# A change to a kernel

A Trainium2 kernel in raw Bass. Each change is traced through the code before it is run; then its result is given, and at the end why.

## The inputs

From the reference program:

~~~python
D_MODEL = 1024
BATCH = 1
SEQ = 1024
DEPTH = 2
CTX_LEN = 256
GRID_W = 64
N_MIXERS = 3
ROPE_BASE = 10000.0
EPS = 1e-6
BLOCK = 128
A_HEADS = 16
A_KV_HEADS = 4
A_GROUP = A_HEADS // A_KV_HEADS
A_HEAD_DIM = D_MODEL // A_HEADS
A_WIDTH = A_HEADS * A_HEAD_DIM
A_KV_WIDTH = A_KV_HEADS * A_HEAD_DIM
A_IN = 2 * A_WIDTH + 2 * A_KV_WIDTH
WINDOW = 128
B_HEADS = 16
B_NOPE = 64
B_ROPE = 32
B_V = 64
B_Q_LORA = D_MODEL // 2
B_KV_LORA = D_MODEL // 4
B_WIDTH = B_HEADS * B_V
B_IN = B_Q_LORA + B_KV_LORA + B_ROPE + B_WIDTH
C_INNER = 2 * D_MODEL
C_HEAD_DIM = 64
C_HEADS = C_INNER // C_HEAD_DIM
C_GROUPS = 4
C_HPG = C_HEADS // C_GROUPS
C_STATE = 128
C_CONV_K = 3
C_CHUNK = 128
C_CONV_DIM = C_INNER + 2 * C_GROUPS * C_STATE
C_IN = C_INNER + C_CONV_DIM + 2 * C_HEADS
DT_MIN = 1e-3
DT_MAX = 1e-1
F32 = jnp.float32
PLE_DIM = 256
RET_HEADS = 4
RET_HEAD_DIM = 128
SB_HEADS = 4
SB_HEAD_DIM = 128
RET_WIDTH = RET_HEADS * RET_HEAD_DIM
SB_WIDTH = SB_HEADS * SB_HEAD_DIM
def setup_inputs(seed=0):
    out = dict(first_inputs(seed))
    for name, value in second_inputs(seed + 1).items():
        if name != "x":
            out[name + "_2"] = value
    return out
def setup_inputs(seed=0):
    import zlib
    import numpy as np
    out = dict(_drawn_inputs(seed))
    spreads = {}
    factors = {'ctx': 3.677,
     'ada_b': 6.358,
     'norm_g': 8.0,
     'a_sink': 8.0,
     'b_q_norm': 8.0,
     'b_w_uq': 3.401,
     'b_kv_norm': 8.0,
     'rwkv_w1_2': 21.515,
     'rwkv_w2_2': 8.0,
     'rwkv_a0_2': 4.103,
     'rwkv_a1_2': 3.935,
     'rwkv_a2_2': 3.957,
     'rwkv_lnx_bias_2': 8.0}
    for name, (base, spread) in spreads.items():
        noise = np.random.default_rng([zlib.crc32(name.encode()), seed]).standard_normal(out[name].shape)
        drawn = base * np.exp(spread * noise) if base else spread * noise
        out[name] = __import__('jax').numpy.asarray(drawn.astype(out[name].dtype))
    for name, factor in factors.items():
        out[name] = (out[name] * factor).astype(out[name].dtype)
    return out
~~~

## The kernel

This version passes the check below. Parts that the changes do not touch are left out, as marked.

~~~python
import math
from contextlib import ExitStack, contextmanager
import numpy as np
import concourse.bass as bass
from concourse import mybir
from concourse.alu_op_type import AluOpType as ALU
F32 = mybir.dt.float32
ACT = mybir.ActivationFunctionType
AX = mybir.AxisListType
P = 128
D = 1024
KD = D // P
CTX_TILES, X_TILES = 2, 8
ALL_TILES = CTX_TILES + X_TILES
BANK = 512
EPS = 1e-6
A_HEADS, A_KV, A_DIM = 16, 4, 64
A_KEYS_X = 3 * P + CTX_TILES * P
A_PADDED = ALL_TILES + 2
B_HEADS, B_NOPE, B_ROPE, B_V = 16, 64, 32, 64
B_QK = B_NOPE + B_ROPE
B_QL, B_KVL = 512, 256
B_KEYS = ALL_TILES * P
R_HEADS, R_DIM = 4, 128
W_HEADS, W_DIM, W_CHUNK = 16, 64, 64
LORA = 64
NEG = -1e30
def axial_tables(dim):
    n = X_TILES * P
    row = np.repeat(np.arange(n // 64), 64).astype(np.float32)
    col = (np.arange(n) % 64).astype(np.float32)
    nf = dim // 4
    inv = (np.float32(10000.0) ** (-np.arange(nf, dtype=np.float32) / np.float32(nf))).astype(np.float32)
# ... lines 34 to 38 left out
    return np.stack([cos, sin], 1).reshape(ALL_TILES, P, 2, dim)
def shape_constants():
    f = np.float32
    c = {"ident": np.eye(P, dtype=f), "rope_a": axial_tables(A_DIM), "rope_b": axial_tables(B_ROPE)}
    q, k = np.arange(P)[:, None], np.arange(P)[None, :]
    mask = np.zeros((X_TILES, P, A_KEYS_X), f)
    mask[:, :, 0:P] = np.where(k >= q, 0, NEG)
    mask[:, :, 2 * P:3 * P] = np.where(k <= q, 0, NEG)
# ... lines 47 to 50 left out
    inv = (f(10000.0) ** (-np.arange(half, dtype=f) / f(half))).astype(f)
    ang = np.arange(X_TILES * P, dtype=f)[:, None] * inv
    c["rope_r"] = np.stack([np.concatenate([np.cos(ang)] * 2, -1),
                            np.concatenate([-np.sin(ang), np.sin(ang)], -1)], 1).astype(f).reshape(X_TILES, P, 2, R_DIM)
    lg = np.log((1.0 - 2.0 ** (-5.0 - np.arange(R_HEADS, dtype=f))).astype(f)).astype(f)
    t = np.arange(P, dtype=f)
    diff = t[:, None] - t[None, :]
    intra = np.where(diff[None] >= 0, np.exp(np.maximum(diff, 0)[None] * lg[:, None, None]), 0).astype(f)
    scale = f(R_DIM ** -0.5)
    c["intra"] = np.ascontiguousarray(intra.transpose(2, 0, 1)) * scale
    c["decay_qk"] = np.stack([np.exp((t + 1)[:, None] * lg), np.exp((P - 1 - t)[:, None] * lg) * scale], 1).astype(f)
# ... lines 62 to 78 stand in the diff
    p, k = columns.shape
    return columns.unsqueeze(2).broadcast_to([p, k, n])
def heads_of(table, heads):
    p, d = table.shape
    return table.unsqueeze(1).broadcast_to([p, heads, d])
@contextmanager
def stage(nc):
    with nc.cleanup_on_exit():
        yield
    nc.all_engine_barrier()
def hold(eng, sem, value):
    eng.wait_ge(sem, value)
    eng.nop(nofuse=True)
def one_table(act):
    act.preload_act_table_set("natural_log_exp_and_others")
class Steps:
    def __init__(self, eng, sem, per, i=0, before=0):
        self.eng, self.sem, self.per, self.round, self.base, self.n = eng, sem, per, i, i * per + before, 0
        self.signalled = None
    def did(self, instruction, signal=None):
        instruction.then_inc(self.sem if signal is None else signal, 1)
        self.n += signal is None
        self.signalled = signal
    def settle(self):
        if self.signalled is None:
            self.eng.wait_ge(self.sem, self.base + self.n)
        else:
            self.eng.wait_ge(self.signalled, self.round + 1)
    def end(self):
        assert self.n == self.per, (self.n, self.per)
class Weights:
    def __init__(self, nc, mem, name, sources):
        self.sources = sources
        self.at = {n: mem.enter_context(nc.sbuf_tensor(f"{name}_{n}", shape, F32)) for n, (shape, _) in sources.items()}
        self.arrived = {n: nc.alloc_semaphore(f"{name}_{n}_in") for n in sources}
    def load(self, sp):
        for n, (shape, source) in self.sources.items():
            sp.dma_start(self.at[n][:, :, :] if len(shape) == 3 else self.at[n][:, :, :, :], source).then_inc(self.arrived[n], 16)
class Front:
    def __init__(self, nc, mem, name, core, gain, shift, psum, one_row=False):
        self.gain, self.shift, self.psum = gain, shift, psum
        self.ident, self.eps = core.ident, core.eps
        self.per = 1 if shift is None else 2
# ... lines 122 to 146 left out
    def dve_columns(self, dve, i, used=None):
# ... lines 148 to 150 left out
        xT = self.psum.rearrange("p (k t) -> p k t", k=KD)
# ... lines 152 to 165 left out
class Core:
    def __init__(self, nc, mem):
        self.x = mem.enter_context(nc.sbuf_tensor("x_rows", [P, ALL_TILES, D], F32))
        self.ident = mem.enter_context(nc.sbuf_tensor("ident", [P, P], F32))[:, :]
        self.eps = mem.enter_context(nc.sbuf_tensor("eps", [P, 1], F32))
        self.psum = mem.enter_context(nc.psum_tensor("psum", [P, 8 * BANK], F32))
        self.gain = mem.enter_context(nc.sbuf_tensor("modulated_gain", [P, 2, 2, KD], F32))
        self.shift = mem.enter_context(nc.sbuf_tensor("modulated_shift", [P, 2, 2, KD], F32))
    def banks(self, first, n=1):
        return self.psum[:, first * BANK:(first + n) * BANK]
# ... lines 176 to 179 left out
def modulation(nc, core, a, rows_out):
    SLOTS, COLS = 6, BANK
    BLOCKS = 3 * D // COLS
    with ExitStack() as mem:
        sb = lambda name, shape: mem.enter_context(nc.sbuf_tensor(name, shape, F32))
# ... lines 185 to 188 left out
        rows = sb("ada_rows", [2, 2, 3 * D])
# ... lines 190 to 193 left out
        act_step, dve_step, silu_made = (nc.alloc_semaphore(n) for n in ("cond_exp", "cond_steps", "cond_silu_made"))
# ... lines 195 to 259 left out
def rope(steps, u, cos, sin, out, tmp, nf):
# ... lines 261 to 263 left out
    uu, tt = halves(u), halves(tmp)
# ... lines 265 to 273 left out
        sb = lambda n, shape: mem.enter_context(nc.sbuf_tensor(f"{name}_{n}", shape, F32))
# ... lines 275 to 345 left out
def window_attention(nc, core, a, weights, load, kT, v, o, first, count, cond):
# ... lines 347 to 349 left out
    KT = KEYS // P
    SCALE = A_DIM ** -0.5
    H = A_HEADS
    with ExitStack() as mem:
        sb = lambda n, shape: mem.enter_context(nc.sbuf_tensor(f"{name}_{n}", shape, F32))
# ... lines 355 to 370 left out
        with nc.Block() as block:
# ... lines 372 to 467 left out
            def _(pe):
# ... lines 469 to 475 left out
                def attend(i, ahead):
# ... lines 477 to 484 left out
                    def scores(h):
# ... lines 486 to 493 left out
                        for t in range(CTX_TILES):
                            last = pe.matmul(keys[:, c:c + P], qT[:, h, :], kT[:, g, (t + 1) * P:(t + 2) * P], start=(c == 0 or c == BANK), stop=True,
                                             skip_group_check=True)
# ... lines 497 to 530 left out
def gate_and_project(nc, core, name, o, first, count, layer, cond, weights, load, gate_row):
    with ExitStack() as mem:
        sb = lambda n, shape: mem.enter_context(nc.sbuf_tensor(f"{name}_{n}", shape, F32))
# ... lines 534 to 537 left out
        gate_in, g_made, silu_made, og_made, ogT_made, ogT_read, y_made, y_steps = (
# ... lines 539 to 630 left out
def latent_projections(nc, core, a, weights, load, q_dram, k_dram, v_dram, first, count, cond):
    name = f"lp{cond}"
    QUERIES = not cond
    H = B_HEADS
    QB = B_QL // P if QUERIES else 0
    VB = B_KVL // P
    with ExitStack() as mem:
        sb = lambda n, shape: mem.enter_context(nc.sbuf_tensor(f"{name}_{n}", shape, F32))
# ... lines 639 to 644 left out
        qT, kT = sb("qT", [B_QK, H, P]), sb("kT", [B_QK, H, P])
# ... lines 646 to 806 left out
def latent_attention(nc, core, q_dram, k_dram, v_dram, o, prefetch):
    name = "la"
    H, K, QT = B_HEADS, B_KEYS, X_TILES
    KT = K // P
    SCALE = B_QK ** -0.5
    UNITS = 2 * QT
    CHUNKS = [(0, 4), (4, 8), (8, KT)]
    with ExitStack() as mem:
        sb = lambda n, shape: mem.enter_context(nc.sbuf_tensor(f"{name}_{n}", shape, F32))
        qT, kT, v = sb("qT", [B_QK, 2, QT * P]), sb("kT", [B_QK, 2, K]), sb("v", [P, 2, KT, 2 * B_V])
# ... lines 817 to 931 left out
def row_norm(nc, core, name, gain_row, store=None, prefetch=None):
    HALF = X_TILES // 2
    with ExitStack() as mem:
        sb = lambda n, shape: mem.enter_context(nc.sbuf_tensor(f"{name}_{n}", shape, F32))
# ... lines 936 to 969 left out
def retention(nc, core, a, weights, o):
    name = "ret"
    H, W = R_HEADS, R_HEADS * R_DIM
    cd = [float(np.exp(np.float32(P) * np.log(np.float32(1.0 - 2.0 ** (-5.0 - h))))) for h in range(H)]
    with ExitStack() as mem:
        sb = lambda n, shape: mem.enter_context(nc.sbuf_tensor(f"{name}_{n}", shape, F32))
        w, table = weights.at["w"], sb("table", [P, X_TILES, 2, R_DIM])
        intra, decay = sb("intra", [P, H, P]), sb("decay", [P, 2, H])
        norm_columns, gn_gain, gn_eps = sb("norm_columns", [P, KD]), sb("gn_gain", [P, W]), sb("gn_eps", [P, 1])
        heads = lambda n: sb(n, [P, H, R_DIM])
        q, k, q_dec, k_dec, v, tmp, silu, on = (heads(n) for n in ("q", "k", "q_dec", "k_dec", "v", "tmp", "silu", "on"))
        qT, kT, q_decT, sT, state = (heads(n) for n in ("qT", "kT", "q_decT", "sT", "state"))
# ... lines 982 to 988 left out
        bank = lambda n: core.banks(n).rearrange("p (h d) -> p h d", h=H)
# ... lines 990 to 1121 left out
def stick_projections(nc, core, a, o, qT, kT, v):
    name = "sp"
    H, W = R_HEADS, R_HEADS * R_DIM
    with ExitStack() as mem:
        sb = lambda n, shape: mem.enter_context(nc.sbuf_tensor(f"{name}_{n}", shape, F32))
# ... lines 1127 to 1129 left out
        norm_in, w_in, z_made, act_moved, qkT_made, qkT_moved = (
            nc.alloc_semaphore(f"{name}_{n}") for n in ("norm_in", "w_in", "z_made", "act_moved", "qkT_made", "qkT_moved"))
        x = lambda i: core.x[:, i + CTX_TILES, :]
        bank = lambda n: core.banks(n).rearrange("p (h d) -> p h d", h=H)
# ... lines 1134 to 1175 left out
                def transpose(i):
                    pe.wait_ge(act_moved, i * ACT_MOVES + 2)
                    pe.wait_ge(qkT_moved, i * 2)
                    for h in range(H):
                        pe.transpose(bank(6)[:, h, :], q[:, h, :], core.ident)
                        last = pe.transpose(bank(7)[:, h, :], k[:, h, :], core.ident)
                    last.then_inc(qkT_made, 1)
# ... lines 1183 to 1188 left out
def stick_breaking(nc, core, a, o, qT, kT, v):
    name = "sk"
    H, N = R_HEADS, X_TILES * P
    SCALE = R_DIM ** -0.5
    with ExitStack() as mem:
        sb = lambda n, shape: mem.enter_context(nc.sbuf_tensor(f"{name}_{n}", shape, F32))
# ... lines 1195 to 1211 left out
        with nc.Block() as block:
# ... lines 1213 to 1217 left out
            def _(act):
                one_table(act)
                with act.Fori(0, H) as h:
                    R = h * X_TILES
                    def softplus_part(n):
# ... lines 1223 to 1225 left out
                        sl = soft[:, n % 2, c0:]
# ... lines 1227 to 1241 left out
            def _(dve):
                dve.memset(ones[:, :], 1.0).then_inc(ones_made, 1)
                dve.wait_ge(masks_in, 32)
                with dve.Fori(0, H) as h:
                    R = h * X_TILES
# ... lines 1247 to 1295 left out
            def _(pe):
                pe.wait_ge(masks_in, 32)
                pe.wait_ge(ones_made, 1)
                with pe.Fori(0, H) as h:
                    R = h * X_TILES
# ... lines 1301 to 1306 left out
                    def after(n):
# ... lines 1308 to 1310 left out
                        for lo, hi in spans(c0):
# ... lines 1312 to 1314 left out
                            if more:
                                last = pe.matmul(after_banks[:, behind:hi], ones[:, :], l1_behind[:, n % 2, behind:hi], start=False, stop=True,
                                                 skip_group_check=True)
# ... lines 1318 to 1337 left out
def project_and_gate(nc, core, a, name, layer, o, weights, rows=None):
    PD = 2
    PB = BANK // (PD * P)
    with ExitStack() as mem:
        sb = lambda n, shape: mem.enter_context(nc.sbuf_tensor(f"{name}_{n}", shape, F32))
        wo, wg, wp = (weights.at[n] for n in ("wo", "wg", "wp"))
        p_rows, pT_all, pT = sb("p_rows", [P, X_TILES, PD * P]), sb("pT_all", [P, X_TILES, PD * P]), sb("pT", [P, PD, P])
        oT, xT, sig, add = sb("oT", [P, KD, P]), sb("xT", [P, KD, P]), sb("sig", [P, D]), sb("add", [P, D])
# ... lines 1346 to 1356 left out
        with nc.Block() as block:
# ... lines 1358 to 1429 left out
            def _(pe):
# ... lines 1431 to 1453 left out
                for t in range(X_TILES):
                    for k in range(PD):
                        at = (t % PB * PD + k) * P
# ... lines 1457 to 1476 left out
def rwkv_projections(nc, core, a, raw):
    name = "rp"
    STREAMS = 6
    LO = LORA
    R, K, V, G, W, A = range(STREAMS)
    ORDER = (W, A, K, R, V, G)
    OUTPUTS = (K, A, R, W, V, G)
    with ExitStack() as mem:
        sb = lambda n, shape: mem.enter_context(nc.sbuf_tensor(f"{name}_{n}", shape, F32))
# ... lines 1486 to 1488 left out
        last, diff, mixed = sb("last", [P, KD, 1]), sb("diff", [P, KD, P]), sb("mixed", [P, 2, KD, P])
        rows = core.x[:, 0:CTX_TILES, :]
# ... lines 1491 to 1495 left out
        w_in = {n: nc.alloc_semaphore(f"{name}_w_in{n}") for n in (R, K, V, G)}
# ... lines 1497 to 1500 left out
        with nc.Block() as block:
# ... lines 1502 to 1538 left out
            def _(dve):
# ... lines 1540 to 1553 left out
                def mix(i, j):
# ... lines 1555 to 1557 left out
                    dve.tensor_tensor(out, out, front.hT[:, :, :], ALU.add).then_inc(mix_made, 1)
# ... lines 1559 to 1583 left out
            def _(pe):
# ... lines 1585 to 1601 left out
                def second_product(i, n):
                    q, m = (W, A).index(n), OUTPUTS.index(n)
# ... lines 1604 to 1608 left out
                def tile(i, ahead):
# ... lines 1610 to 1612 left out
                    second_product(i, A)
                    first_product(i, 3)
                    second_product(i, W)
                    first_product(i, 4)
                    if ahead:
                        front.pe_transpose(pe, i + 1)
                    first_product(i, 5)
                with pe.Fori(0, X_TILES - 1) as i:
                    tile(i, True)
                tile(X_TILES - 1, False)
def rwkv_scan(nc, core, a, raw, y_dram):
# ... lines 1624 to 1631 stand in the diff
        r, k, b, kk, sw, v = (row(n) for n in ("r", "k", "b", "kk", "sw", "v"))
        kx, bx, kkx = (row(n) for n in ("kx", "bx", "kkx"))
        e0, e1, e2, t1, t2 = (row(n) for n in ("e0", "e1", "e2", "t1", "t2"))
        rx = e1
        g, y = core.x[:, 0, :], core.x[:, 1, :]
        PARAMS = ("rwkv_k_k_2", "rwkv_k_a_2", "rwkv_r_k_2", "rwkv_lnx_gain_2", "rwkv_lnx_bias_2")
# ... lines 1638 to 1648 stand in the diff
        apart = lambda banks: banks.rearrange("p (e n d) -> p n e d", e=2, n=PAIRS)
        pairs = lambda t: t.rearrange("p (n e) d -> p n e d", e=2)
        SIGNALS = ("params_in", "rows_in", "LC_made", "sw_in", "x_ready", "y_done", "stored", "g_in", "y_prod", "bonus_used", "v_in",
# ... lines 1652 to 1667 stand in the diff
                for src, dst in zip(PARAMS, (k_k, k_a, r_k, lnx_g, lnx_b)):
# ... lines 1669 to 1675 stand in the diff
                    for n, dst in ((1, k), (5, b), (0, r)):
                        sp.dma_start(dst[:, :], raw[n][at(i), :]).then_inc(q["rows_in"], 16)
                def tile(i, behind):
                    hold(sp, q["LC_made"], i + 1)
                    sp.dma_start(sw[:, :], raw[4][at(i + 1), :]).then_inc(q["sw_in"], 16)
                    hold(sp, q["x_ready"], i * 4 + 4)
                    load_scaled(i + 1)
                    if behind:
                        hold(sp, q["y_done"], i)
                        sp.dma_start(y_dram[at(i - 1), :], y).then_inc(q["stored"], 16)
                        sp.dma_start(g, raw[3][at(i), :]).then_inc(q["g_in"], 16)
                    hold(sp, q["y_prod"], i + 1)
                    hold(sp, q["bonus_used"], i + 1)
                    sp.dma_start(v[:, :], raw[2][at(i + 1), :]).then_inc(q["v_in"], 16)
                sp.dma_start(sw[:, :], raw[4][at(0), :]).then_inc(q["sw_in"], 16)
                load_scaled(0)
                sp.dma_start(v[:, :], raw[2][at(0), :]).then_inc(q["v_in"], 16)
                sp.dma_start(g, raw[3][at(0), :]).then_inc(q["g_in"], 16)
# ... lines 1694 to 1696 left out
                for t in (X_TILES - 2, X_TILES - 1):
                    sp.wait_ge(q["y_done"], t + 1)
                    sp.dma_start(y_dram[at(t), :], y).then_inc(q["stored"], 16)
                    if t + 1 < X_TILES:
                        sp.dma_start(g, raw[3][at(t + 1), :]).then_inc(q["g_in"], 16)
                sp.wait_ge(q["stored"], X_TILES * 16)
            @block.scalar
            def _(act):
                one_table(act)
                copy = lambda out, in_: act.activation(out, in_, ACT.Copy)
                by_pair = lambda banks: banks.rearrange("p (n t) -> p n t", n=PAIRS)
# ... lines 1708 to 1727 left out
                def norm_heads(i):
                    act.wait_ge(q["var_made"], i + 1)
                    act.activation(var[:, :], var[:, :], ACT.Ln, scale=1.0 / N, bias=ln_eps[:, :]).then_inc(q["act_steps"], 1)
                    act.wait_ge(q["act_steps"], i + 1)
                    act.activation(var[:, :], var[:, :], ACT.Exp, scale=-0.5).then_inc(q["rstd_made"], 1)
                def tile(i, behind, ahead):
                    for n, bank in ((0, 0), (1, 4)):
                        act.wait_ge(q["xT_made"], i * 2 + n + 1)
                        copy(xT[:, :, n, :], by_pair(core.banks(bank, 2))).then_inc(q["xT_moved"], 1)
                    act.wait_ge(q["LC_made"], i + 1)
                    act.wait_ge(q["s_moved"], i * CHUNKS + 1)
                    act.activation(eC[:, :, :], core.banks(2)[:, 0:PAIRS * CHUNKS].rearrange("p (n c) -> p n c", c=CHUNKS), ACT.Exp).then_inc(q["eC_made"], 1)
                    if behind:
                        square_deviations(i - 1)
                    act.wait_ge(q["g_prod"], i + 1)
                    copy(U[:, :, :], by_head(core.banks(0, 2))).then_inc(q["g_moved"], 1)
                    if ahead:
                        decays(i + 1)
                    if behind:
                        norm_heads(i - 1)
                    if ahead:
# ... lines 1749 to 1755 stand in the diff
                    act.activation(U[:, :, :], by_head(core.banks(4, 2)), ACT.Copy, scale=-1.0).then_inc(q["tg_moved"], 1)
                decays(0)
                decays_before(0)
                square_keys(0)
                norm_keys(0)
                tile(0, False, True)
                with act.Fori(1, X_TILES - 1) as i:
# ... lines 1763 to 1767 left out
            def _(dve):
                tt = dve.tensor_tensor
                dve.memset(ln_eps[:, :], 64e-5)
                dve.memset(S[:, :, :], 0.0).then_inc(q["s_moved"], 1)
                dve.wait_ge(q["params_in"], (len(PARAMS) + 7) * 16)
                def keys(i):
                    steps = Steps(dve, q["key_steps"], KEY_STEPS, i)
                    do, settle = steps.did, steps.settle
                    dve.wait_ge(q["rows_in"], (i + 1) * 48)
                    do(tt(kk[:, :], k[:, :], k_k[:, :], ALU.mult), q["kk_made"])
                    do(dve.scalar_tensor_tensor(t1[:, :], b[:, :], -1.0, k_a[:, :], ALU.add, ALU.mult))
# ... lines 1779 to 1791 left out
                def scale_rows(i):
                    dve.wait_ge(q["L_moved"], (i + 1) * 2)
                    dve.wait_ge(q["before_moved"], i + 1)
                    for out, row, decay in ((kkx, kk, e0), (bx, b, e2), (rx, r, e1), (kx, k, e2)):
                        tt(out[:, :], row[:, :], decay[:, :], ALU.mult).then_inc(q["x_ready"], 1)
# ... lines 1797 to 1805 left out
                def bonus_values(i, behind):
                    dve.wait_ge(q["v_in"], (i + 1) * 16)
                    if behind:
                        hold(dve, q["stored"], i * 16)
                    tt(heads(y), heads(v), fan(bonus[:, :], N), ALU.mult).then_inc(q["bonus_used"], 1)
                    dve.wait_ge(q["bonus_used"], i + 1)
                    tt(y, y, lnx_b[:, :], ALU.add).then_inc(q["y_started"], 1)
                def deviations(i):
                    dve.wait_ge(q["y_prod"], i + 1)
                    Y = apart(core.banks(6, 2))
                    dve.tensor_reduce(mean[:, :].rearrange("p (n e) -> p n e", e=2), Y, AX.X, ALU.add).then_inc(q["mean_steps"], 1)
                    dve.wait_ge(q["mean_steps"], i * 2 + 1)
                    dve.tensor_scalar(mean[:, :], mean[:, :], 1.0 / N, None, ALU.mult).then_inc(q["mean_steps"], 1)
                    dve.wait_ge(q["mean_steps"], i * 2 + 2)
                    tt(pairs(heads(t1)), Y, pairs(fan(mean[:, :], N)), ALU.subtract).then_inc(q["dev_made"], 1)
                def finish(i, part):
                    if part == 0:
                        dve.wait_ge(q["dev_squared"], i + 1)
                        dve.tensor_reduce(var[:, :], heads(t2), AX.X, ALU.add).then_inc(q["var_made"], 1)
                    elif part == 1:
                        dve.wait_ge(q["rstd_made"], i + 1)
                        tt(heads(t1), heads(t1), fan(var[:, :], N), ALU.mult).then_inc(q["y_steps"], 1)
                    elif part == 2:
                        dve.wait_ge(q["y_steps"], i * 3 + 1)
                        tt(t1[:, :], t1[:, :], lnx_g[:, :], ALU.mult).then_inc(q["y_steps"], 1)
                    elif part == 3:
                        dve.wait_ge(q["y_steps"], i * 3 + 2)
                        dve.wait_ge(q["y_started"], i + 1)
                        tt(y, y, t1[:, :], ALU.add).then_inc(q["y_steps"], 1)
                    else:
                        dve.wait_ge(q["y_steps"], i * 3 + 3)
                        dve.wait_ge(q["g_in"], (i + 1) * 16)
                        tt(y, y, g, ALU.mult).then_inc(q["y_done"], 1)
                def tile(i, behind, ahead):
# ... lines 1840 to 1870 stand in the diff
                        if behind and m - FINISH_FROM in range(5):
                            finish(i - 1, m - FINISH_FROM)
                        if m == UNITS - 3:
                            bonus_values(i, behind)
                    if ahead:
                        keys(i + 1)
                    for c in range(CHUNKS):
                        rows = slice(c * C, (c + 1) * C)
                        dve.wait_ge(q["u_made"], i * CHUNKS + (c + 1))
                        dve.wait_ge(q["tg_moved"], i + 1)
                        tt(pairs(U[rows, :, :]), pairs(U[rows, :, :]), apart(core.banks(0, 2)[rows, :]), ALU.subtract).then_inc(q["u_moved"], 1)
                        dve.wait_ge(q["s_prod"], i * CHUNKS + (c + 1))
                        tt(S[:, :, :], S[:, :, :], core.banks(2).rearrange("p (n d) -> p n d", n=PAIRS), ALU.add).then_inc(q["s_summed"], 1)
                        dve.wait_ge(q["s_summed"], i * CHUNKS + (c + 1))
                        tt(S[:, :, :], S[:, :, :], fan(eC[:, :, c], N), ALU.mult).then_inc(q["s_moved"], 1)
# ... lines 1886 to 1900 left out
            def _(pe):
# ... lines 1902 to 1907 left out
                def decays_before(i):
                    pe.wait_ge(q["L_moved"], (i + 1) * 2)
                    for c in range(2):
                        last = pe.matmul(core.banks(c), decay_before[:, :], sw[:, c * BANK:(c + 1) * BANK], start=True, stop=True)
                    last.then_inc(q["before_made"], 1)
                def tile(i, behind, ahead):
                    at = lambda h: slice((h % 2) * N, (h % 2 + 1) * N)
                    head = lambda h: slice(h * N, (h + 1) * N)
                    split = lambda h: slice((h % 2) * BANK + (h // 2) * N, (h % 2) * BANK + (h // 2 + 1) * N)
                    for n, (src, bank, signal) in enumerate(((kkx, 0, "xT_made"), (bx, 2, "bkT_made"), (rx, 4, "xT_made"), (kx, 6, "bkT_made"))):
# ... lines 1918 to 1920 left out
                        if n == 1:
                            hold(pe, q["s_moved"], i * CHUNKS + 1)
                        if n == 3 and behind:
                            pe.wait_ge(q["dev_made"], i)
                        for p in range(PAIRS):
                            last = pe.transpose(core.banks(bank, 2)[:, p * P:(p + 1) * P], src[:, p * P:(p + 1) * P], core.ident)
                        last.then_inc(q[signal], 1)
                    pe.wait_ge(q["bkT_moved"], i * 2 + 1)
                    for n in range(PAIRS):
                        last = pe.matmul(core.banks(2)[:, n * CHUNKS:(n + 1) * CHUNKS], sw[:, n * P:(n + 1) * P], decay_of[:, :], start=True, stop=True)
# ... lines 1931 to 1976 stand in the diff
                        if ahead and m == DECAYS_FROM:
                            pe.wait_ge(q["g_moved"], i + 1)
# ... lines 1979 to 2000 stand in the diff
                                      start=(h < 2), stop=True, skip_group_check=True)
                        hold(pe, q["u_moved"], i * CHUNKS + (c + 1))
                        for h in range(H):
                            out = core.banks(2)[at(h), (h // 2) * N:(h // 2 + 1) * N]
                            pe.matmul(out, bx[rows, head(h)], U[rows, h, :], start=True, stop=False)
# ... lines 2006 to 2014 stand in the diff
                tile(0, False, True)
                with pe.Fori(1, X_TILES - 1) as i:
                    tile(i, True, True)
                tile(X_TILES - 1, True, False)
def program(nc, a, out):
    with ExitStack() as mem:
        core = Core(nc, mem)
        rows = nc.dram_tensor("modulation_rows", [2, 2, 3 * D], F32, kind="Internal").ap()
        with stage(nc):
            modulation(nc, core, a, rows)
        x_tiles, ctx_tiles = (CTX_TILES, X_TILES, 0), (0, CTX_TILES, 1)
        both = ((ctx_tiles, True), (x_tiles, False))
        w_gate = ([P, KD, D], weight_blocks(a["a_w_in"][0][:, D + 2 * A_KV * A_DIM:]))
        with ExitStack() as layer:
            o = layer.enter_context(nc.sbuf_tensor("window_o", [P, ALL_TILES, D], F32))
            with ExitStack() as keys:
                kT = keys.enter_context(nc.sbuf_tensor("window_kT", [A_DIM, A_KV, A_PADDED * P], F32))
# ... lines 2032 to 2073 left out
        with ExitStack() as layer:
# ... lines 2075 to 2084 left out
            with ExitStack() as heads:
                qT, kT = (heads.enter_context(nc.sbuf_tensor(n, [P, R_HEADS, X_TILES * P], F32)) for n in ("stick_qT", "stick_kT"))
# ... lines 2087 to 2122 left out
        array = _np.ascontiguousarray(source[name])
# ... lines 2124 to 2129 left out
~~~

## The check

Each version is built for the chip and then run in the instruction-level simulator with its race detector on. The run must end, and the outputs must be finite and agree with the reference within bounds. A version can fail by a data race, a semaphore race, a deadlock, NaN or inf, wrong values, a read of memory that it has not written, or a refusal by the build. The simulator fills memory that was never written with NaN and refuses most reads of bytes that still belong to an earlier tile.

## Change 1, to the kernel above

~~~diff
--- before.py
+++ after.py
@@ -62,17 +62,15 @@
     c["later"] = (q > k).astype(f)
     c["strict"] = (q < k).astype(f)
     same = (q // W_CHUNK) == (k // W_CHUNK)
-    c["chunk_strict"] = ((q < k) & same).astype(f)
-    c["chunk_upto"] = ((q <= k) & same).astype(f)
-    levels = []
-    b = 1
-    while b < W_CHUNK:
-        levels.append(((q // (2 * b) == k // (2 * b)) & (q % (2 * b) >= b) & (k % (2 * b) < b)).astype(f))
-        b *= 2
-    c["levels"] = np.stack(levels, 1)
-    c["level0_T"] = np.ascontiguousarray(levels[0].T)
+    sl, tl = np.arange(P)[:, None] % W_CHUNK, np.arange(W_CHUNK)[None, :]
+    c["chunk_masks"] = np.stack([sl < tl, sl <= tl], 1).astype(f)
+    below = lambda b: (sl // (2 * b) == tl // (2 * b)) & (sl % (2 * b) >= b) & (tl % (2 * b) < b)
+    above = lambda b: (sl // (2 * b) == tl // (2 * b)) & (tl % (2 * b) >= b) & (sl % (2 * b) < b)
+    c["levels"] = np.stack([below(2 ** n) for n in range(1, 6)], 1).astype(f)
+    c["first_level"] = np.stack([-below(1).astype(f), -above(1).astype(f)], 1)
+    c["chunk_ident"] = (sl == tl).astype(f)
     decay = f(-math.exp(-0.5))
-    c["decay_upto"], c["decay_before"] = c["chunk_upto"] * decay, c["chunk_strict"] * decay
+    c["decay_upto"], c["decay_before"] = ((q <= k) & same).astype(f) * decay, ((q < k) & same).astype(f) * decay
     c["decay_of"] = np.stack([(np.arange(P) // W_CHUNK == i) for i in range(P // W_CHUNK)], 1).astype(f) * decay
     return c
 def fan(columns, n):
@@ -1624,8 +1622,9 @@
     name = "rs"
     H, N, PAIRS, CHUNKS = W_HEADS, W_DIM, W_HEADS // 2, P // W_CHUNK
     C = W_CHUNK
-    LEVELS = 6
+    LEVELS = 5
     GROUPS, GH = 4, W_HEADS // 4
+    QUADS = W_HEADS // 4
     with ExitStack() as mem:
         sb = lambda n, shape: mem.enter_context(nc.sbuf_tensor(f"{name}_{n}", shape, F32))
         row = lambda n: sb(n, [P, D])
@@ -1638,11 +1637,12 @@
         k_k, k_a, r_k, lnx_g, lnx_b = (row(n) for n in ("k_k", "k_a", "r_k", "lnx_g", "lnx_b"))
         xT = sb("xT", [P, PAIRS, 2, P])
         bT, kT = sb("bT", [P, PAIRS, P]), sb("kT", [P, PAIRS, P])
-        A = sb("A", [P, H, 4, P])
-        T, TT, Z = sb("T", [P, H, P]), sb("TT", [P, H, P]), sb("Z", [P, H, P])
-        U, HmT, S = sb("U", [P, H, N]), sb("HmT", [P, PAIRS, P]), sb("S", [P, PAIRS, N])
-        decay_upto, decay_before, decay_of, levels, masks = sb("decay_upto", [P, P]), sb("decay_before", [P, P]), sb("decay_of", [P, CHUNKS]), sb("levels", [P, LEVELS, P]), sb("masks", [P, 2, P])
-        level0_T = sb("level0_T", [P, P])
+        A = sb("A", [P, H, 4, C])
+        inv, Z = sb("inverse", [P, 2, H, C]), sb("Z", [P, H, C])
+        T, TT = inv[:, 0, :, :], inv[:, 1, :, :]
+        U, HmT, S = sb("U", [P, H, N]), sb("HmT", [P, CHUNKS, PAIRS, C]), sb("S", [P, PAIRS, N])
+        decay_upto, decay_before, decay_of, levels, masks = sb("decay_upto", [P, P]), sb("decay_before", [P, P]), sb("decay_of", [P, CHUNKS]), sb("levels", [P, LEVELS, C]), sb("masks", [P, 2, C])
+        first_level, chunk_ident = sb("first_level", [P, 2, C]), sb("chunk_ident", [P, C])
         eC, bonus, norm, mean, var = sb("eC", [P, PAIRS, CHUNKS]), sb("bonus", [P, H]), sb("norm", [P, H]), sb("mean", [P, H]), sb("var", [P, H])
         ln_eps = sb("ln_eps", [P, 1])
         heads = lambda t: t[:, :].rearrange("p (h d) -> p h d", h=H)
@@ -1652,16 +1652,15 @@
                    "L_made", "L_moved", "before_made", "before_moved", "kk_made", "kk_squared", "ss_made", "ln_made", "rnorm_made",
                    "dev_made", "dev_squared", "var_made", "act_steps", "rstd_made", "xT_made", "xT_moved", "s_moved", "eC_made", "g_prod",
                    "g_moved", "hm_made", "hm_moved", "tg_made", "tg_moved", "key_steps", "bonus_steps", "y_started", "mean_steps",
-                   "y_steps", "bkT_made", "bkT_moved", "a_made", "a_masked", "z_made", "z_moved", "join_made", "joined", "tt_made",
+                   "y_steps", "bkT_made", "bkT_moved", "a_made", "a_masked", "l_made", "first_steps", "z_made", "z_moved", "join_made", "joined",
                    "u_made", "u_moved", "s_prod", "s_summed")
         q = {n: nc.alloc_semaphore(f"{name}_{n}") for n in SIGNALS}
         KEY_STEPS = 5
-        A_BANKS = (0, 1, 4, 5)
-        DECAYS_FROM = GROUPS
-        FINISH_FROM = GROUPS + 2
+        A_BANKS = ((0, 1), (4, 5))
+        FIRST_STEPS = 4
+        DECAYS_FROM = 0
+        FINISH_FROM = 2
         UNITS = LEVELS * GROUPS
-        joined_by = lambda m: 2 * (m + 1) if m < UNITS - GROUPS else 2 * (UNITS - GROUPS) + (m - (UNITS - GROUPS) + 1)
-        JOINS = joined_by(UNITS - 1)
         with nc.Block() as block:
             @block.sync
             def _(sp):
@@ -1669,7 +1668,7 @@
                     flat = a[src][0].rearrange("h d -> (h d)") if src == "rwkv_r_k_2" else a[src][0]
                     sp.dma_start(dst[:, :], flat.partition_broadcast(P)).then_inc(q["params_in"], 16)
                 for src, dst in (("decay_upto", decay_upto[:, :]), ("decay_before", decay_before[:, :]), ("decay_of", decay_of[:, :]), ("levels", levels[:, :, :]),
-                                 ("chunk_strict", masks[:, 0, :]), ("chunk_upto", masks[:, 1, :]), ("level0_T", level0_T[:, :])):
+                                 ("chunk_masks", masks[:, :, :]), ("first_level", first_level[:, :, :]), ("chunk_ident", chunk_ident[:, :])):
                     sp.dma_start(dst, a[src]).then_inc(q["params_in"], 16)
                 at = lambda i: slice(i * P, (i + 1) * P) if isinstance(i, int) else bass.ds(i * P, P)
                 def load_scaled(i):
@@ -1749,7 +1748,7 @@
                         decays_before(i + 1)
                         square_keys(i + 1)
                     act.wait_ge(q["hm_made"], i + 1)
-                    copy(HmT[:, :, :], by_pair(core.banks(2, 2))).then_inc(q["hm_moved"], 1)
+                    copy(HmT[:, :, :, :], core.banks(2, 2).rearrange("p (c n t) -> p c n t", c=CHUNKS, n=PAIRS)).then_inc(q["hm_moved"], 1)
                     if ahead:
                         norm_keys(i + 1)
                     act.wait_ge(q["tg_made"], i + 1)
@@ -1840,31 +1839,39 @@
                     for n, (bank, dst) in enumerate(((2, bT), (6, kT))):
                         dve.wait_ge(q["bkT_made"], i * 2 + n + 1)
                         dve.tensor_copy(dst[:, :, :], core.banks(bank, 2).rearrange("p (n t) -> p n t", n=PAIRS)).then_inc(q["bkT_moved"], 1)
-                    for h in range(H):
-                        dve.wait_ge(q["a_made"], i * H + (h + 1))
-                        tt(A[:, h, :, :].rearrange("p (u m) t -> p u m t", u=2), core.banks(A_BANKS[h % 4]).rearrange("p (u m t) -> p u m t", u=2, m=2),
-                           masks[:, :, :].unsqueeze(1).broadcast_to([P, 2, 2, P]), ALU.mult).then_inc(q["a_masked"], 1)
+                    for n in range(QUADS):
+                        dve.wait_ge(q["a_made"], i * QUADS + (n + 1))
+                        for e in range(2):
+                            bank = core.banks(A_BANKS[n % 2][e]).rearrange("p (h u mt) -> p h u mt", h=2, u=2)
+                            tt(A[:, bass.ds(4 * n + e, 2, step=2), :, :].rearrange("p h (u m) t -> p h u (m t)", u=2), bank,
+                               masks[:, :, :].rearrange("p m t -> p (m t)").unsqueeze(1).unsqueeze(1).broadcast_to([P, 2, 2, 2 * C]),
+                               ALU.mult).then_inc(q["a_masked"], 1)
+                    for_heads = lambda t, n: t.unsqueeze(1).broadcast_to([P, n, C])
                     grp = lambda t, m: t[:, (m % GROUPS) * GH:(m % GROUPS + 1) * GH, :]
-                    bank = lambda n: core.banks(n).rearrange("p (h t) -> p h t", h=GH)
-                    for_heads = lambda t: t.unsqueeze(1).broadcast_to([P, GH, P])
+                    def first_level_of_both():
+                        steps = Steps(dve, q["first_steps"], FIRST_STEPS, i)
+                        dve.wait_ge(q["a_masked"], (i + 1) * QUADS * 2)
+                        steps.did(tt(TT, A[:, :, 0, :], for_heads(first_level[:, 1, :], H), ALU.mult))
+                        dve.wait_ge(q["l_made"], i + 1)
+                        for e in range(2):
+                            steps.did(tt(pairs(T)[:, :, e, :], core.banks(2 + e).rearrange("p (n t) -> p n t", n=PAIRS),
+                                         for_heads(first_level[:, 0, :], PAIRS), ALU.mult))
+                        steps.settle()
+                        both = inv[:, :, :, :].rearrange("p u h t -> p (u h) t")
+                        steps.did(tt(both, both, for_heads(chunk_ident[:, :], 2 * H), ALU.add))
+                        steps.end()
                     def move_z(m):
                         dve.wait_ge(q["z_made"], i * UNITS + (m + 1))
-                        tt(grp(Z, m), bank(2 + m % 2), for_heads(levels[:, m // GROUPS, :]), ALU.mult).then_inc(q["z_moved"], 1)
+                        tt(grp(Z, m), core.banks(2 + m % 2)[:, 0:GH * C].rearrange("p (h t) -> p h t", h=GH),
+                           for_heads(levels[:, m // GROUPS, :], GH), ALU.mult).then_inc(q["z_moved"], 1)
                     def join(m):
-                        dve.wait_ge(q["join_made"], i * (UNITS - GROUPS) + (m - GROUPS + 1))
-                        tt(grp(TT, m), grp(TT, m), bank(6 + m % 2), ALU.subtract).then_inc(q["joined"], 1)
-                        if m < UNITS - GROUPS:
-                            tt(grp(T, m), grp(T, m), bank(4 + m % 2), ALU.subtract).then_inc(q["joined"], 1)
-                    for m in range(GROUPS):
-                        move_z(m)
-                        dve.wait_ge(q["a_masked"], i * H + (m + 1) * GH)
-                        tt(grp(TT, m), A[:, m * GH:(m + 1) * GH, 0, :], for_heads(level0_T[:, :]), ALU.mult).then_inc(q["tt_made"], 1)
-                        dve.wait_ge(q["z_moved"], i * UNITS + (m + 1))
-                        tt(grp(T, m), for_heads(core.ident), grp(Z, m), ALU.subtract).then_inc(q["joined"], 1)
-                        dve.wait_ge(q["tt_made"], i * GROUPS + (m + 1))
-                        tt(grp(TT, m), for_heads(core.ident), grp(TT, m), ALU.subtract).then_inc(q["joined"], 1)
-                    move_z(GROUPS)
-                    for m in range(GROUPS, UNITS):
+                        dve.wait_ge(q["join_made"], i * UNITS + (m + 1))
+                        first = 0 if m < UNITS - GROUPS else 1
+                        part = inv[:, first:, (m % GROUPS) * GH:(m % GROUPS + 1) * GH, :].rearrange("p u h t -> p u (h t)")
+                        tt(part, part, core.banks(4 + m % 4).rearrange("p (u c) -> p u c", u=2)[:, first:, :], ALU.subtract).then_inc(q["joined"], 1)
+                    first_level_of_both()
+                    move_z(0)
+                    for m in range(UNITS):
                         if m + 1 < UNITS:
                             move_z(m + 1)
                         join(m)
@@ -1931,46 +1938,59 @@
                     last.then_inc(q["LC_made"], 1)
                     pe.wait_ge(q["xT_moved"], (i + 1) * 2)
                     pe.wait_ge(q["bkT_moved"], (i + 1) * 2)
-                    for h in range(H):
-                        if h >= len(A_BANKS):
-                            hold(pe, q["a_masked"], i * H + (h + 1 - len(A_BANKS)))
-                        out = core.banks(A_BANKS[h % 4])
-                        both = xT[at(h), h // 2, :, :].rearrange("p a t -> p (a t)")
-                        pe.matmul(out[:, 0:2 * P], bT[at(h), h // 2, :], both, start=True, stop=True)
-                        pe.matmul(out[:, 2 * P:4 * P], kT[at(h), h // 2, :], both, start=True, stop=True).then_inc(q["a_made"], 1)
+                    chunk = lambda c: slice(c * C, (c + 1) * C)
+                    for n in range(QUADS):
+                        if n >= 2:
+                            hold(pe, q["a_masked"], i * (QUADS * 2) + (n - 1) * 2)
+                        for u, src in enumerate((bT, kT)):
+                            for p in (2 * n, 2 * n + 1):
+                                for e, c in ((0, 0), (1, 1), (0, 1), (1, 0)):
+                                    rows = slice(e * N, (e + 1) * N)
+                                    at_col = (p % 2) * 4 * C + u * 2 * C
+                                    out = core.banks(A_BANKS[n % 2][e])[chunk(c), at_col:at_col + 2 * C].rearrange("p (m t) -> p m t", m=2)
+                                    last = pe.matmul(out, src[rows, p, chunk(c)], xT[rows, p, :, chunk(c)], start=True, stop=True)
+                        last.then_inc(q["a_made"], 1)
+                    pe.wait_ge(q["eC_made"], i + 1)
+                    for p in range(PAIRS):
+                        for e, c in ((0, 0), (1, 1), (0, 1), (1, 0)):
+                            rows = slice(e * N, (e + 1) * N)
+                            last = pe.matmul(core.banks(2 + e)[chunk(c), p * C:(p + 1) * C], xT[rows, p, 0, chunk(c)], bT[rows, p, chunk(c)],
+                                             start=True, stop=True)
+                    last.then_inc(q["l_made"], 1)
                     def z(m):
                         if m < GROUPS:
-                            pe.wait_ge(q["a_masked"], i * H + (m + 1) * GH)
+                            pe.wait_ge(q["first_steps"], (i + 1) * FIRST_STEPS)
                         else:
-                            pe.wait_ge(q["joined"], i * JOINS + 2 * (m - GROUPS + 1))
+                            pe.wait_ge(q["joined"], i * UNITS + (m - GROUPS + 1))
                         pe.wait_ge(q["z_moved"], i * UNITS + max(m - 1, 0))
                         for n in range(GH):
                             h = (m % GROUPS) * GH + n
-                            out = core.banks(2 + m % 2)[:, n * P:(n + 1) * P]
-                            if m < GROUPS:
-                                last = pe.transpose(out, A[:, h, 0, :], core.ident)
-                            else:
-                                last = pe.matmul(out, A[:, h, 0, :], T[:, h, :], start=True, stop=True)
+                            for c in range(CHUNKS):
+                                last = pe.matmul(core.banks(2 + m % 2)[chunk(c), n * C:(n + 1) * C], A[chunk(c), h, 0, :], T[chunk(c), h, :],
+                                                 start=True, stop=True)
                         last.then_inc(q["z_made"], 1)
                     def join(m):
                         pe.wait_ge(q["z_moved"], i * UNITS + (m + 1))
-                        pe.wait_ge(q["joined"], i * JOINS + (joined_by(m - 2) if m > GROUPS + 1 else 2 * GROUPS))
+                        if m >= 4:
+                            pe.wait_ge(q["joined"], i * UNITS + (m - 3))
+                        bank = core.banks(4 + m % 4)
                         for n in range(GH):
                             h = (m % GROUPS) * GH + n
                             if m < UNITS - GROUPS:
-                                pe.matmul(core.banks(4 + m % 2)[:, n * P:(n + 1) * P], TT[:, h, :], Z[:, h, :], start=True, stop=True)
-                            last = pe.matmul(core.banks(6 + m % 2)[:, n * P:(n + 1) * P], Z[:, h, :], TT[:, h, :], start=True, stop=True)
+                                for c in range(CHUNKS):
+                                    pe.matmul(bank[chunk(c), n * C:(n + 1) * C], TT[chunk(c), h, :], Z[chunk(c), h, :], start=True, stop=True)
+                            for c in range(CHUNKS):
+                                last = pe.matmul(bank[chunk(c), (GH + n) * C:(GH + n + 1) * C], Z[chunk(c), h, :], TT[chunk(c), h, :],
+                                                 start=True, stop=True)
                         last.then_inc(q["join_made"], 1)
-                    pe.wait_ge(q["eC_made"], i + 1)
-                    for m in range(GROUPS):
-                        z(m)
-                    pe.wait_ge(q["a_masked"], (i + 1) * H)
+                    pe.wait_ge(q["a_masked"], (i + 1) * QUADS * 2)
                     pe.wait_ge(q["v_in"], (i + 1) * 16)
                     for h in range(H):
-                        last = pe.matmul(core.banks(0, 2)[:, head(h)], A[:, h, 2, :], v[:, head(h)], start=True, stop=True)
+                        for c in range(CHUNKS):
+                            last = pe.matmul(core.banks(0, 2)[chunk(c), head(h)], A[chunk(c), h, 2, :], v[chunk(c), head(h)], start=True, stop=True)
                     last.then_inc(q["g_prod"], 1)
-                    z(GROUPS)
-                    for m in range(GROUPS, UNITS):
+                    z(0)
+                    for m in range(UNITS):
                         if m + 1 < UNITS:
                             z(m + 1)
                         join(m)
@@ -1979,22 +1999,25 @@
                             decays(i + 1)
                         if ahead and m == DECAYS_FROM + 4:
                             decays_before(i + 1)
-                    pe.wait_ge(q["joined"], (i + 1) * JOINS)
+                    pe.wait_ge(q["joined"], (i + 1) * UNITS)
                     for h in range(H):
-                        last = pe.matmul(core.banks(2, 2)[at(h), (h // 2) * P:(h // 2 + 1) * P], kkx[:, head(h)], TT[:, h, :], start=True, stop=True)
+                        for c in range(CHUNKS):
+                            last = pe.matmul(core.banks(2 + c)[at(h), (h // 2) * C:(h // 2 + 1) * C], kkx[chunk(c), head(h)], TT[chunk(c), h, :],
+                                             start=True, stop=True)
                     last.then_inc(q["hm_made"], 1)
                     pe.wait_ge(q["g_moved"], i + 1)
                     if ahead:
                         pe.wait_ge(q["before_moved"], i + 2)
                     for h in range(H):
-                        last = pe.matmul(core.banks(4, 2)[:, head(h)], TT[:, h, :], U[:, h, :], start=True, stop=True)
+                        for c in range(CHUNKS):
+                            last = pe.matmul(core.banks(4, 2)[chunk(c), head(h)], TT[chunk(c), h, :], U[chunk(c), h, :], start=True, stop=True)
                     last.then_inc(q["tg_made"], 1)
                     pe.wait_ge(q["hm_moved"], i + 1)
                     for c in range(CHUNKS):
                         rows = slice(c * C, (c + 1) * C)
                         hold(pe, q["s_moved"], i * CHUNKS + (c + 1))
                         for h in range(H):
-                            last = pe.matmul(core.banks(0, 2)[rows, split(h)], HmT[at(h), h // 2, rows], S[at(h), h // 2, :], start=True, stop=True)
+                            last = pe.matmul(core.banks(0, 2)[rows, split(h)], HmT[at(h), c, h // 2, :], S[at(h), h // 2, :], start=True, stop=True)
                         last.then_inc(q["u_made"], 1)
                         for h in range(H):
                             pe.matmul(core.banks(6, 2)[rows, split(h)], xT[at(h), h // 2, 1, rows], S[at(h), h // 2, :],
@@ -2006,9 +2029,12 @@
                             last = pe.matmul(out, kx[rows, head(h)], v[rows, head(h)], start=False, stop=True)
                         last.then_inc(q["s_prod"], 1)
                     for h in range(H):
-                        out = core.banks(6, 2)[:, split(h)]
-                        pe.matmul(out, A[:, h, 1, :], U[:, h, :], start=False, stop=True, skip_group_check=True)
-                        last = pe.matmul(out, A[:, h, 3, :], v[:, head(h)], start=False, stop=True, skip_group_check=True)
+                        for c in range(CHUNKS):
+                            pe.matmul(core.banks(6, 2)[chunk(c), split(h)], A[chunk(c), h, 1, :], U[chunk(c), h, :],
+                                      start=False, stop=True, skip_group_check=True)
+                        for c in range(CHUNKS):
+                            last = pe.matmul(core.banks(6, 2)[chunk(c), split(h)], A[chunk(c), h, 3, :], v[chunk(c), head(h)],
+                                             start=False, stop=True, skip_group_check=True)
                     last.then_inc(q["y_prod"], 1)
                 decays(0)
                 decays_before(0)
~~~

### Trace

1. Hunks in order.
 - `shape_constants`: `chunk_masks` [P,2,64], `levels` [P,5,64] (b = 2..32), `first_level` [P,2,64] (negated), `chunk_ident` [P,64]; decay matrices rewritten inline.
 - `rwkv_scan` setup: `LEVELS` 6 to 5, `QUADS` = 4, `A` [P,16,4,64], `inv` [P,2,16,64] viewed as `T`/`TT`, `Z` narrowed, `HmT` laid out by chunk.
 - Signals: `l_made` and `first_steps` added, `tt_made` removed. `A_BANKS` ((0,1),(4,5)), `DECAYS_FROM` 0, `FINISH_FROM` 2, `UNITS` 20, `joined` once per unit.
 - SP: three constant sources renamed. ACT: `HmT` copy in (c n t) order.
 - DVE: quad masking, `first_level_of_both`, new `move_z` and `join`.
 - PE: A in quads (banks 0,1,4,5), L in banks 2,3, z in 2,3, joins in 4..7, then G, Hm, TG and y per 64-row chunk.

2. Constants. `sl` is [P,1] and `tl` [1,64], so `sl < tl` is [128,64]. Stacking gives [128,2,64], [128,5,64] and [128,2,64], matching `masks`, `levels` and `first_level`. `-below(1).astype(f)` negates a float array, not a bool one. The decay expressions give the same values as before. The list still has seven DMAs, so `(len(PARAMS) + 7) * 16` = 192 equals 12 transfers. How `a` collects the constants is left out.

3. A layout. Does each product reach its head? For pair p, half e, the head is 2p+e. Column offset is `(p % 2) * 4 * C + u * 2 * C`, i.e. 256·(p%2)+128u, then m·64+t. DVE reads it as "(h u mt)" into heads 4n+e and 4n+e+2, the heads of p = 2n and 2n+1. Slots are b·kkx, b·rx, k·kkx, k·rx, as the later indices 0 to 3 expect. Each operand has three free dims (2,2,128), as many as the old one, and only one is in PSUM. The last quad, n=3, fills heads 12..15.

4. Row tiles. Could two row tiles meet in a bank and quadrant? In A and L the row tile is e and the bank is `A_BANKS[n % 2][e]` or `2 + e`, so each row tile has its own bank. Both column tiles of it write disjoint partitions. Hm has row tile c and bank 2+c, also separate.

5. z, join, G and TG use row tile c, output partitions `chunk(c)`, and one bank for both c. The Trainium skill's PSUM page measures the collision per bank and 32-partition quadrant, with different quadrants clean between engines; it also quotes a vendor rule that different row tiles may not access one bank at once. Here c=0 writes quadrants 0,1 and c=1 quadrants 2,3. The measured row-tile collision is for one bank × quadrant, which these never share. The vendor's stricter wording leaves a residual risk.

6. Semaphore counts for A. `a_made` rises once per quad on the last matmul; the TensorE page states matmuls complete in program order. `a_masked` rises 2 per quad, 8 per tile. PE hold at n=2 is 8i+2 (quad 0 read out of banks 0,1), at n=3 is 8i+4 (quad 1 out of 4,5). G into banks 0,1 waits for 8(i+1). At n=0 and 1, `xT_moved` has freed banks 0,1,4,5. Writing A in tile i waits for `a_made` of tile i, after PE's last reads in tile i-1.

7. L in banks 2,3. Bank 2 held `LC`, read by ACT for `eC`. The `eC_made` wait now stands before L. ACT needs `xT_made`, `LC_made` and `s_moved` ≥ 2i+1 for it, all produced earlier, so no cycle. Bank 3 was freed by `bkT_moved`. Out is kkx_t·b_s, lower triangular, and `first_level[:, 0, :]` is -below: T = I - L on level 0. TT uses A slot 0 with -above, the transpose.

8. `first_steps`: one op for TT, two for T, settle at 4i+3, one addition: total 4, so `end()` holds. The RAW of `both` on the same engine is covered by `settle`. The removed `tt_made` waits served ops that no longer exist. PE `z(0)` waits for 4(i+1), which also shows banks 2,3 read. Do old PE reads of TT remain? They precede `a_made` of this tile.

9. z/join pipeline, UNITS=20. `z(2)` waits `z_moved` 20i+1, freeing bank 2. `z(4)` waits `joined` 20i+1; DVE has done join(0) before `move_z(4)`. `z(19)` waits 20i+16 and `z_moved` 20i+18. Join banks 4..7: m=0..3 find A masked and `bkT_moved` complete; m=4 waits 20i+1, m=19 waits 20i+16, each being unit m-4. The DVE read of T and TT written four units earlier is ordered through `joined`, `z`, `z_made`.

10. Join arithmetic. `TT` as stationary and `Z` as moving gives T·Z in columns 0:256; Z with TT gives the transpose update in 256:512. DVE splits the bank as u=2, c=256. At m=16..19 `first` = 1 selects only TT, and PE writes only its half. Nothing later in the tile reads T. Levels index m//4 runs 0..4.

11. Earlier decays. After join(0), PE waits `g_moved` i+1 before banks 0,1 are reused. ACT copies U, then runs `decays(i + 1)`. Does ACT overwrite `rx` (aliased to `e1`) too soon? ACT already waited for `xT_made` 2i+2. DVE is past scaling, since join(0) needs its `z_moved`. `decays_before` at m=4 waits `L_moved`. The body of `decays` is left out.

12. Finish parts fall on m=2..6. Part 0 supplies `var_made`; part 1 at m=3 waits `rstd_made`, for which ACT first needs `L_made`, sent by PE after m=0. No cycle. `bonus_values` at m=17 waits for the store after `y_done` at m=6; the order is preserved.

13. Tail. Hm waits `joined` 20(i+1), hence banks 2,3 are read. ACT's "(c n t)" is 2·8·64=1024, matching `HmT[at(h), c, h // 2, :]`. The first write of bank 2 by S products follows `hm_moved`. TG into banks 4,5 follows all joins, and `before_moved` i+2 remains before banks 0,1 are reused.

14. y accumulation. `start=(h < 2)` on the S products clears banks 6,7 for each chunk's quadrants; the later `start=False` matmuls add to set bits. Chunk 1 of bank 6 is first written by row tile 0 and later by row tile 1, but 32 state matmuls and a hold lie between. U is complete for both chunks through `u_moved`.

15. Weighing. Buffers shrink, so space does not bind; `bass.ds(4 * n + e, 2, step=2)` is a new builder form. The riskiest access is the pair of row tiles sharing a bank, closed by disjoint `chunk(c)` outputs; next is L over `LC`, closed by `pe.wait_ge(q["eC_made"], i + 1)`. No fault was found, so the forecast is that the version passes.

Verdict before the run: it passes the check (chance of passing: 82 in 100).

### Result

The version failed with a data race.

~~~text
PsumBankConflict: PSUM bank conflict (core 0): PE WRITE(psum) and the earlier PE WRITE(psum) both use PSUM bank 6, partitions 64-95, and nothing orders them: the earlier instruction is PE instruction #10339 and engine PE is only synchronized with PE instructions through #10324. PSUM collision: two Tensor Engine matmuls from different row tiles (stationary operands at SBUF partitions 0 and 64, tiling mode 64x64) write the same PSUM bank quadrant (partitions 64-127 and 64-127) without ordering. The PE array runs different row tiles of one tiling mode concurrently; on trn2 this is NRT error 1004 (PSUM_COLLISION) at 4 or more fp32 columns per matmul and silently wrong sums at 1-2 columns.
Prior Instruction I-11200 :  PE Matmult out=[dt.float32@psum_set+265664:[[4096, 64], [1, 64]]] in=[dt.float32@rs_S_set+448:[[512, 64], [1, 64]], dt.float32@rs_xT_set+1984:[[2048, 64], [1, 64]]] start_tensor_calc=False stop_tensor_calc=True tile_size=(64, 64) tile_position=(0, 64) 
Current Instruction I-11237 :  PE Matmult out=[dt.float32@psum_set+265216:[[4096, 64], [1, 64]]] in=[dt.float32@rs_U_set+65536:[[1024, 64], [1, 64]], dt.float32@rs_A_set+262208:[[4096, 64], [1, 64]]] start_tensor_calc=False stop_tensor_calc=True tile_size=(64, 64) tile_position=(64, 64) 
~~~

## Trying a fix

Step 14 of the trace found this reuse of bank 6: I-11200 is the chunk 1 state product of h=14, I-11237 the `A[chunk(c), h, 1, :]` product of h=0, c=1. Its matmuls and hold between do not order them: `u_moved` reaches only `u_made`, #10324, before #10339. A wait on `s_prod` must.

~~~diff
--- before.py
+++ after.py
@@ -2029,4 +2029,5 @@
                             last = pe.matmul(out, kx[rows, head(h)], v[rows, head(h)], start=False, stop=True)
                         last.then_inc(q["s_prod"], 1)
+                    hold(pe, q["s_prod"], (i + 1) * CHUNKS)
                     for h in range(H):
                         for c in range(CHUNKS):
~~~

`s_prod` rises twice per tile, the second time on a matmul issued after every state product, so the hold at 2(i+1) orders row tile 0 before row tile 64 in bank 6. PE sends the signal itself before the hold, so no cycle arises, and its next increment follows the hold. The other printed row-tile switches within one bank and quadrant already stand behind waits. What remains is a fault in later tiles or left-out lines that this stop hid. Chance of passing: 87 in 100.

The patched version passed the check.

The run confirms that PE lacked an order between the chunk 1 state products and the final loop; the patched version was not run on a chip. The hold cures the fault, since `s_prod` reaches 2(i+1) only behind every state product of the tile. It also waits for the 32 state-update matmuls of chunk 1 in bank 2, which this fault does not require. An increment on the last state product, awaited at the same place, would order less.

## Why change 1 failed

The deciding rule is that two matmuls from different row tiles of one tiling mode, writing one bank and quadrant, need a wait or an explicit drain that orders them. The Trainium skill's PSUM page gives the collision as measured on trn2.

In the kernel before the change, the final loop used all 128 rows of `A`. That is likely what protected it, since the rule concerns row tiles of one tiling mode.

With 34 matmuls between the pair (h = 15, the 32 of the state update and the final loop's first product of chunk 0), whether it overlaps on a chip is not run and unclear.

The trace in hindsight. Step 14 found the very place and closed it wrongly: "Chunk 1 of bank 6 is first written by row tile 0 and later by row tile 1, but 32 state matmuls and a hold lie between." The count of 32 is right. What was assumed is that distance and any hold give an order.

The hold is `hold(pe, q["u_moved"], i * CHUNKS + (c + 1))`. Following it back leads to `last.then_inc(q["u_made"], 1)`, printed before the state products, so it proves nothing about them. The only later PE increment before the final loop, `s_prod`, was awaited on PE through `s_moved` at the next chunk, and after c = 1 no such wait stood before that loop. The patched version awaits `s_prod` directly there.

Step 15 then rested on "disjoint `chunk(c)` outputs". Those separate chunks within one loop, yet leave out the earlier loop, where the row tile is `at(h)` and not `chunk(c)`. Step 5 has the same limit: it compared only c = 0 with c = 1 inside each loop. Its rule for one bank and quadrant was exactly the one step 14 needed.

To carry over. When matmuls are placed in row tiles, compare each with earlier matmuls from another row tile of the same tiling mode in the same bank and quadrant. Trace the wait between them back to its PE increment, and count it only if that increment comes at or after the earlier write.
